# A change to a kernel

A Trainium2 kernel in raw Bass. Each change is traced through the code before it is run; then its result is given, and at the end why.

## The inputs

From the reference program:

~~~python
D_MODEL = 1024
BATCH = 1
SEQ = 128
DEPTH = 2
DEC_BATCH = 1
DEC_SEQ = 512
PAST_LEN = 128
GRID_W = 64
N_EVEN = (DEPTH + 1) // 2
N_ODD = DEPTH // 2
EPS = 1e-6
Q_BLOCK = 128
ROPE_BASE = 10000.0
B_HEADS = 8
B_KV_HEADS = 2
B_HEAD_DIM = 64
A_HEADS = 4
A_QK_DIM = 64
A_V_DIM = 128
A_CHUNK = 64
EVEN_IN = B_HEADS * B_HEAD_DIM + 2 * B_KV_HEADS * B_HEAD_DIM + A_HEADS * (2 * A_QK_DIM + 2 * A_V_DIM) + 4 * A_HEADS
EVEN_MIX = B_HEADS * B_HEAD_DIM + A_HEADS * A_V_DIM
C_HEADS = 8
C_Q_LORA = 384
C_KV_LORA = 256
C_NOPE = 64
C_ROPE = 32
C_V = 64
D_RNN = 512
RG_BLOCKS = 8
RG_BW = D_RNN // RG_BLOCKS
RG_C = 8.0
CONV_W = 4
CONV_LEFT = 2
ODD_IN = C_Q_LORA + C_KV_LORA + C_ROPE + 2 * D_RNN
ODD_MIX = C_HEADS * C_V + D_RNN
N_EXPERTS = 16
EXPERT_FF = 512
EC_CAPACITY = 2
kernel_name = 'hybrid_diffusion_prefix_step'
~~~

The reference program's inputs, by name, type and shape:

~~~text
x_prompt: float32 [1, 128, 1024]
x_sample: float32 [1, 512, 1024]
state_mlstm_C: float32 [1, 1, 2, 4, 64, 128]
state_mlstm_n: float32 [1, 1, 2, 4, 64]
state_mlstm_m: float32 [1, 1, 2, 4]
cache_gqa_k: float32 [1, 1, 128, 2, 64]
cache_gqa_v: float32 [1, 1, 128, 2, 64]
cache_mla_ckv: float32 [1, 1, 128, 256]
cache_mla_krope: float32 [1, 1, 128, 32]
state_rglru_h: float32 [1, 1, 2, 512]
c: float32 [1, 1024]
c_ctx: float32 [1024]
norm1_w: float32 [2, 1024]
norm2_w: float32 [2, 1024]
final_norm_w: float32 [1024]
ada_w: float32 [2, 1024, 6144]
ada_b: float32 [2, 6144]
ev_w_in: float32 [1, 1024, 2320]
ev_w_out: float32 [1, 1024, 1024]
gqa_q_norm: float32 [1, 64]
gqa_k_norm: float32 [1, 64]
mlstm_gate_b: float32 [1, 16]
mlstm_norm_w: float32 [1, 512]
od_w_in: float32 [1, 1024, 1696]
od_w_out: float32 [1, 1024, 1024]
mla_q_norm: float32 [1, 384]
mla_kv_norm: float32 [1, 256]
mla_w_uq: float32 [1, 384, 768]
mla_w_ukv: float32 [1, 256, 1024]
rg_conv_w: float32 [1, 4, 512]
rg_conv_b: float32 [1, 512]
rg_wa: float32 [1, 2, 8, 64, 64]
rg_ba: float32 [1, 2, 512]
rg_wx: float32 [1, 2, 8, 64, 64]
rg_bx: float32 [1, 2, 512]
rg_lambda: float32 [1, 2, 512]
router_w: float32 [2, 1024, 16]
exp_w_gate: float32 [2, 16, 1024, 512]
exp_w_up: float32 [2, 16, 1024, 512]
exp_w_down: float32 [2, 16, 512, 1024]
~~~

## The kernel

This version passes the check below. Parts that the changes do not touch are left out, as marked.

~~~python
import itertools
import math
from contextlib import ExitStack
import concourse.bass as bass
from concourse import mybir
F32 = mybir.dt.float32
F32R = mybir.dt.float32r
U32 = mybir.dt.uint32
I32 = mybir.dt.int32
BF16 = mybir.dt.bfloat16
ALU = mybir.AluOpType
ACT = mybir.ActivationFunctionType
AX = mybir.AxisListType
P = 128
D = 1024
KD = D // P
# ... lines 17 to 37 left out
NE, FF = 16, 512
CAPS, CAPP = NS * 2 // NE, NP * 2 // NE
CAP = CAPS + CAPP
FB = FF // P
# ... lines 42 to 53 left out
class Carve:
    def __init__(self, ap, at=0):
        self.ap, self.at = ap, at
    def __call__(self, *dims):
# ... lines 58 to 67 left out
        return a.rearrange(spec, **{k: v for k, v in zip(names[1:], dims[1:])})
def build(nc, A, O):
    ctx = ExitStack()
    with ctx:
# ... lines 72 to 99 left out
        psum = ctx.enter_context(nc.psum_tensor("psum", [P, 8, 512], F32))
        def bank(n, w=512):
# ... lines 102 to 147 left out
        GR = 52
# ... lines 149 to 200 left out
        def front():
            s = {n: sem("f0_" + n) for n in ("consts", "cin", "silu", "fixed", "ada", "row_act", "row_dve", "modT", "modcol", "recip", "diag", "tmp", "tmpa", "xhigh",
                                             "gb", "ssq", "root", "own", "mown", "turned", "mm", "act", "dve",
                                             "used", "rows", "stored0", "stored1", "bias0", "bias1", "xlow", "whigh", "wlow", "zero", "m0", "tabs", "late", "ones",
# ... lines 205 to 214 left out
            ROWS = 5 * KD
# ... lines 216 to 227 left out
            plan = [("rows", 0), ("xs", 0), ("modcols", 0), ("turn", 0), ("split", 0), ("xs", 1), ("apply", 0), ("turn", 1), ("unit", 0), ("xs", 2), ("apply", 1),
# ... lines 229 to 262 left out
            with nc.Block("front") as block:
                @block.sync
                def _(sp):
# ... lines 266 to 301 left out
                    for p, (c, k) in enumerate(pieces):
# ... lines 303 to 315 left out
                        if p % KD == 3 and p > KD:
                            sp.wait_ge(s["rows"], p // KD)
# ... lines 318 to 321 left out
                    sp.wait_ge(s["rows"], len(pieces) // KD)
# ... lines 323 to 332 left out
                def _(pe):
# ... lines 334 to 369 left out
                    def piece(n):
# ... lines 371 to 375 left out
                        if k == 0 and n >= 2 * KD:
                            pe.wait_ge(s["rows"], n // KD - 1)
# ... lines 378 to 445 left out
                def _(act):
# ... lines 447 to 499 left out
                    for what, n in plan:
                        if what == "rows":
# ... lines 502 to 537 left out
                def _(dve):
# ... lines 539 to 583 left out
                    def gate(step):
                        both = ((slice(0, 20), P - 1), (slice(32, GR), 0))
                        if step == 1:
                            dve.wait_ge(s["zero"], 1)
                            dve.wait_ge(s["gT"], 1)
                            for q, _ in both:
                                dve.tensor_copy(g_f[q], psum[q, 4, P:2 * P]).then_inc(s["gL"], 1)
                            for q, _ in both:
# ... lines 592 to 605 left out
                            for q, e in both:
# ... lines 607 to 616 left out
                            dve.sem_inc(s["S"], 1)
                        elif step == 3:
# ... lines 619 to 622 left out
                            for q, e in both:
# ... lines 624 to 631 left out
                            for q, e in both:
# ... lines 633 to 677 left out
                    for what, n in plan:
                        if what == "rows":
# ... lines 680 to 709 left out
                        elif what == "piece" and n % KD == KD - 1:
# ... lines 711 to 714 left out
                            dve.sem_inc(s["rows"], 1)
# ... lines 716 to 737 left out
        def mlstm():
            s = {n: sem("ml_" + n) for n in ("kw", "upd", "carry", "qw", "qt", "qc", "ow",
                                             "mask", "E", "st", "W", "inter", "out", "own", "dn", "fwd", "both", "sq", "root",
                                             "last_root", "halves", "ready", "turned", "copied", "h")}
# ... lines 742 to 763 left out
            with nc.Block("mlstm") as block:
                @block.gpsimd
                def _(pool):
# ... lines 767 to 775 left out
                    both = (slice(0, 64), slice(64, P))
                    def key_halves(g):
                        own, other = both[g], both[1 - g]
# ... lines 779 to 788 left out
                def _(pe):
# ... lines 790 to 807 left out
                    def bounds(i, d):
# ... lines 809 to 811 left out
                        pe.matmul(bank(2 + d).rearrange("p (i n) -> p i n", i=4), identb[:, :], maskb[:, d, :].unsqueeze(1).to_broadcast([P, 4, P]),
                                  start=True, stop=False, skip_group_check=True)
                        for n in range(4):
                            r, j = n // 2, n % 2
                            mm = pe.matmul(psum[:, 2 + d, n * P:(n + 1) * P], pick[0:64 + GR, 32 * d + AH * t + 2 * j + r:32 * d + AH * t + 2 * j + r + 1].to_broadcast([64 + GR, P]), nm_r[0:64 + GR, :],
                                           start=False, stop=(n == 3), skip_group_check=True)
# ... lines 818 to 827 left out
                    def from_state(i, d):
                        t = order[i]
                        for j in range(2):
                            for r in range(2):
                                pe.matmul(psum[:, 4 + 2 * d + r, j * 129:(j + 1) * 129], mq1[r * 64:r * 64 + 64, d, j, t * P:(t + 1) * P],
                                          state(d, turn_of(d, t))[r * 64:r * 64 + 64, j, :], start=(j == 0), stop=False, skip_group_check=True)
                    def from_tile(i, d):
                        t = order[i]
                        pe.wait_ge(s["W"], 2 * i + d + 1)
                        for j in range(2):
                            for r in range(2):
                                mm = pe.matmul(psum[:, 4 + 2 * d + r, j * 129:(j + 1) * 129], E[:, i % 2, d, 2 * r + j, :],
                                               values_of(t)[:, 2 * j + r, :], start=(t == PT and j == 0), stop=(j == 1), skip_group_check=True)
                        mm.then_inc(s["out"], 1)
                    def turn(n):
                        t = order[n]
                        pe.wait_ge(s["ready"], n + 1)
# ... lines 845 to 856 left out
                    for i, t in enumerate(order):
# ... lines 858 to 868 left out
                        if i:
                            pe.wait_ge(s["both"], i)
# ... lines 871 to 878 left out
                def _(act):
# ... lines 880 to 895 left out
                    def squares(i):
                        act.wait_ge(s["both"], i + 1)
# ... lines 898 to 925 left out
                def _(dve):
# ... lines 927 to 965 left out
                    def backward(i):
# ... lines 967 to 975 left out
                        ins.then_inc(s["both"], 1)
# ... lines 977 to 982 left out
                    def gated(n):
# ... lines 984 to 988 left out
                        ins.then_inc(s["ready"], 1)
# ... lines 990 to 1021 left out
        def attention(name, heads, scale, q_of, k_of, v_of, slots, tmp, extra=None, short=0):
# ... lines 1023 to 1038 left out
            def rows(u):
# ... lines 1040 to 1050 left out
            with nc.Block(name) as block:
# ... lines 1052 to 1144 left out
                def _(act):
                    if "scalar" in extra:
                        extra["scalar"](act)
                    for i in range(N + NB - 1):
# ... lines 1149 to 1155 left out
                        if i < N:
# ... lines 1157 to 1159 left out
                            act.activation(rows(i), scores(i), ACT.Exp, bias=nb[:, i % NB:i % NB + 1], scale=scale,
# ... lines 1161 to 1219 left out
        EXPERT_ORDER = [(0, 0), (1, 0)]
# ... lines 1221 to 1223 left out
        PLACE_OF = {w: m for m, w in enumerate(EXPERT_ORDER)}
# ... lines 1225 to 1228 left out
        SLOT_AT = [("ring", 4 * 4096), ("ring", 5 * 4096), ("extra", 0), ("proj", PROJ_SLOT), ("ring", 2 * 4096), ("ring", 0), ("ring", 3 * 4096), ("ring", 4096),
                   ("xT", 0), ("xT", 4096), ("hold", 0)]
        NSLOT = len(SLOT_AT)
        AT_ONCE = 4
        LAST_SLOTS = (2, 7, 3, 8)
        wraw = [nc.alloc_sbuf_tensor_at(f"wraw{i}", [P, 4096], F32, offset=place[n] + 4 * at) for i, (n, at) in enumerate(SLOT_AT)]
        PARTS = 4
        SLOT_OF = [m % NSLOT for m in range(3 * NE - 4)] + list(LAST_SLOTS)
        FREED_BY = [max([x for x in range(m) if SLOT_OF[x] == SLOT_OF[m]], default=None) for m in range(3 * NE)]
        def load_piece(sp, l, m, i, ready):
# ... lines 1239 to 1244 left out
            sp.dma_start(wraw[SLOT_OF[m]][:, i * w:(i + 1) * w], piece).then_inc(ready[SLOT_OF[m]], 16)
        def load_weights(sp, l, m, ready):
            for i in range(PARTS):
                load_piece(sp, l, m, i, ready)
        def landed(m):
            return 16 * PARTS * SLOT_OF[:m + 1].count(SLOT_OF[m])
# ... lines 1251 to 1253 left out
        PICK = projf[:, EXPERT_TOP - FB * CAP:EXPERT_TOP]
        chan = Carve(projf, 800)(5, KD)
        scale_of, shift_of = chan[:, 0:2], chan[:, 2:4]
        def out_and_route(l, early, ready, following, x_in, final_w=None):
# ... lines 1258 to 1323 left out
            ROWS, AT, ROUNDS = (B0 + NE, NE), (0, CAPS), (CAPS // 8, CAPP // 8)
# ... lines 1325 to 1328 left out
            def choose(dve, own, c):
                a, rows = aff[c], ROWS[c]
                for r in range(ROUNDS[c]):
                    at = AT[c] + 8 * r
                    v8 = vals[0:rows, at:at + 8]
                    own.link(dve.max(v8, a))
                    own.link(dve.max_index(iu[0:rows, at:at + 8], v8, a))
# ... lines 1336 to 1345 left out
            def sync_after(sp, selected):
                sp.wait_ge(s["lg"], TILES)
                sp.wait_ge(s["st"], 16 * ST)
                load_weights(sp, l, AT_ONCE + 4, ready)
                sp.wait_ge(selected, 1)
                load_weights(sp, l, AT_ONCE + 5, ready)
# ... lines 1352 to 1354 left out
                load_weights(sp, l, AT_ONCE + 6, ready)
# ... lines 1356 to 1421 left out
            then = experts(l, ready, routed, following, x_in, final_w)
            with nc.Block(f"out_{l}") as block:
                @block.sync
                def _(sp):
# ... lines 1426 to 1431 left out
                    with nc.allow_non_contiguous_dma(reason="64-byte rows"):
# ... lines 1433 to 1437 left out
                    for m in range(AT_ONCE):
                        load_weights(sp, l, m, ready)
# ... lines 1440 to 1449 left out
                    for k in range(KD):
# ... lines 1451 to 1454 left out
                        for m in range(2):
                            load_piece(sp, l, AT_ONCE + 2 * (k // PARTS) + m, k % PARTS, ready)
# ... lines 1457 to 1669 left out
        def experts(l, ready, routed, following, x_in, final_w=None):
# ... lines 1671 to 1679 left out
            xgT, hidT_even = cs(2, KD, CAP), cs(FB, CAP)
            hidT = (hidT_even, hid[:, 0:FB * CAP].rearrange("p (f c) -> p f c", c=CAP))
            sgT = sg[:, 0:FB * CAP]
            WT = 64
# ... lines 1684 to 1691 left out
            def hidden_banks(e):
                return (5, 3) if e % 2 else (2, 6)
            def down_banks(e):
                return (4, 7) if e < NE - 1 else (2, 6)
            def sync(sp):
# ... lines 1697 to 1703 left out
                for m in range(NSLOT, M):
                    sp.wait_ge(s["mm"], FREED_BY[m] + 1)
                    load_weights(sp, l, m, ready)
                if following:
                    following["sync_last"](sp, s["mm"])
                sp.wait_ge(s["mm"], PLACE_OF[1, NE - 1] + 1)
                sp.dma_start(ids[0:CAP, :], A["token_ids"].to_broadcast([CAP, NT])).then_inc(s["ids"], 16)
                if final_w:
                    sp.dma_start(projf[:, D:2 * D], A["final_norm_w"].rearrange("(a n) -> a n", a=1).to_broadcast([P, D])).then_inc(final_w, 16)
                sp.wait_ge(s["sc"], 16 * (NE - 1))
                for t in range(TILES):
                    sp.dma_start(xr[:, t, :], x_rows[t * P:(t + 1) * P, :]).then_inc(x_in[t], 16)
            def gpsimd(pool):
                def gather(e):
                    if e >= 3:
                        pool.wait_ge(s["xT"], 2 * e)
                    pool.indirect_dma_start(xg[0:CAP, e % 2, :], None, xm_rows,
                                            bass.IndirectOffsetOnAxis(ap=idx[:, e:e + 1], axis=0)).then_inc(s[f"gat{e % 2}"], 16)
                def scatter(e):
                    pool.wait_ge(s["ys"], e + 1)
                    pool.indirect_dma_start(x_rows, bass.IndirectOffsetOnAxis(ap=idx[:, e:e + 1], axis=0), ye[0:CAP, :], None,
                                            compute_op=ALU.add).then_inc(s["sc"], 16)
                routed["pool_samples"](pool)
                pool.indirect_dma_start(xg[0:CAPS, 1, :], None, xm_rows[0:NS, :],
                                        bass.IndirectOffsetOnAxis(ap=idx[0:CAPS, 1:2], axis=0)).then_inc(s["gat1"], 16)
                routed["pool_prompts"](pool)
                gather(2)
                routed["pool_rows"](pool)
                for e in range(NE):
                    if 1 <= e < NE - 2:
                        gather(e + 2)
                    if e:
                        scatter(e - 1)
                if following:
                    following["gpsimd_last"](pool)
                pool.wait_ge(s["sc"], 16 * (NE - 1))
            def tensor(pe):
                def turn_rows(e, rows):
                    for h in range(2):
                        for k in range(4):
                            mm = pe.transpose(bank(h)[:, k * CAP + rows.start:k * CAP + rows.stop], xg[rows, e % 2, 4 * h + k::KD], ident[rows, rows])
                        mm.then_inc(s["xT"], 1)
                def turn(e):
                    pe.wait_ge(s[f"gat{e % 2}"], 16 * ((e - 1) // 2 + 1))
                    pe.wait_ge(s["xca"], e + 1)
                    pe.wait_ge(s["xcd"], e + 1)
                    turn_rows(e, slice(0, CAP))
                def samples(b, xs, pair, first, last):
                    for q in range(4):
                        mm = pe.matmul(psum[quad(q, 32), b, :], xs[:, quad(q % 2, 32)], pair[q // 2], start=first, stop=last)
                    return mm
                def prompts(b, xs, pair, first, last):
                    for q in range(4):
                        mm = pe.matmul(psum[quad(q, CAPP), b, 0:QP], xs[:, CAPS:CAP], pair[q // 2][:, q % 2 * QP:(q % 2 + 1) * QP],
                                       start=first, stop=last)
                    return mm
                def first_hidden():
                    pe.wait_ge(s["selc"], 1)
                    for k in range(4):
                        mm = pe.transpose(bank(k // 2)[:, k % 2 * P:(k % 2 + 1) * P], picked_s[:, k, :], ident[:, :])
                    mm.then_inc(s["xT"], 2)
                    for m in (0, 1):
                        pe.wait_ge(ready[m], landed(m))
                    pairs = [[wraw[m][:, k * 512:(k + 1) * 512] for m in (0, 1)] for k in range(KD)]
                    for n, k in enumerate((0, 4, 1, 5, 2, 6, 3, 7)):
                        if n < 3:
                            pe.wait_ge(s["xk"], n + 1)
                        elif n == 3:
                            pe.wait_ge(s["xca"], 1)
                        elif n == 4:
                            pe.wait_ge(s["xcd"], 1)
                        if n == 2:
                            routed["tensor_chosen"](pe)
                        if n == 5:
                            routed["tensor_prompts"](pe, s["sel"])
                        if n == 7:
                            pe.wait_ge(s["selc"], 2)
                            for j in range(2):
                                mm = pe.transpose(bank(j)[:, 0:P], picked_p[:, j, :], ident[:, :])
                            mm.then_inc(s["xT"], 2)
                        samples(2, xgT[:, 0, k, :], pairs[k], n == 0, n == KD - 1)
                    pe.wait_ge(s["xca"], 2)
                    pe.wait_ge(s["xcd"], 2)
                    for k in range(KD):
                        if k == 4:
                            pe.wait_ge(s["gat1"], 16)
# ... lines 1790 to 1814 stand in the diff
                        mm = pe.transpose(bank(6)[:, f * CAP:(f + 1) * CAP], hid[0:CAP, f * P:(f + 1) * P], ident[0:CAP, 0:CAP])
                    mm.then_inc(s["hT"], 1)
                def down(e):
                    m = PLACE_OF[2, e]
                    if e:
                        pe.wait_ge(s["hid"], e + 1)
                    else:
                        pe.wait_ge(s["hs"], 4)
                    if 0 < e < NE - 1:
                        pe.wait_ge(s["ys"], e)
                    pe.wait_ge(ready[SLOT_OF[m]], landed(m))
                    b, bp = down_banks(e)
                    for f in range(FB):
                        pair = [wraw[SLOT_OF[m]][:, f * D + c * 512:f * D + (c + 1) * 512] for c in range(2)]
                        samples(b, hidT[e % 2][:, f, :], pair, f == 0, f == FB - 1)
                        mm = prompts(bp, hidT[e % 2][:, f, :], pair, f == 0, f == FB - 1)
                    mm.then_inc(s["mm"], 1)
                routed["tensor_choice"](pe, s["sel"])
                first_hidden()
                for e in range(1, NE):
                    into_hidden(e, 0)
                    if e == 1:
                        turn_first_hidden()
                    elif e < NE - 1:
                        turn(e + 1)
                    into_hidden(e, 1)
                    if e == 1:
                        turn(2)
                    down(e - 1)
                if following:
                    following["tensor_last"](pe)
                down(NE - 1)
                keep_busy(pe, 30 if following else 18, 5)
            def scalar(act):
                def modulate(e, conds):
                    for k in range(4):
                        for c in conds:
                            lo, hi = ((0, CAPS), (CAPS, CAP))[c]
                            ins = act.activation(xgT[:, e % 2, k, lo:hi], bank(0)[:, k * CAP + lo:k * CAP + hi], ACT.Identity,
                                                 scale=scale_of[:, c, k:k + 1], bias=shift_of[:, c, k:k + 1])
                    ins.then_inc(s["xca"], 1)
                def modulate_picked(k):
                    return act.activation(xgT[:, 0, k, 0:CAPS], bank(0)[:, k % 4 * P + k // 4 * CAPS:k % 4 * P + (k // 4 + 1) * CAPS], ACT.Identity,
                                          scale=scale_of[:, 0, k:k + 1], bias=shift_of[:, 0, k:k + 1])
                def modulate_prompts(k):
                    return act.activation(xgT[:, :, k, CAPS:CAP], bank(0)[:, 16 * k:16 * k + 2 * CAPP].rearrange("p (e n) -> p e n", e=2), ACT.Identity,
                                          scale=scale_of[:, 1, k:k + 1], bias=shift_of[:, 1, k:k + 1])
                def turned_rows(e):
                    act.wait_ge(s["xT"], 2 * e + 3)
                    if e >= 2:
                        act.wait_ge(s["mm"], PLACE_OF[1, e - 2] + 1)
                    modulate(e, (0, 1) if e > 1 else (0,))
                def turned_first_hidden():
# ... lines 1868 to 1874 stand in the diff
                    act.wait_ge(s["mm"], PLACE_OF[1, 0] + 1)
                    b, bp = FIRST_BANKS
                    act.activation(sg[S2, 0:FF], psum[0:CAPS, b, :], ACT.Silu).then_inc(s["hs"], 1)
                    for q in range(2):
                        act.activation(sg[quad(2 + q, CAPP), FF:FF + QP], psum[quad(q, CAPP), bp, 0:QP], ACT.Silu).then_inc(s["hs"], 1)
                routed["scalar_prompts"](act)
                act.wait_ge(s["sel"], 1)
                act.activation(picked_s, bank(1).rearrange("p (k d) -> p k d", k=4), ACT.Copy).then_inc(s["selc"], 1)
                act.wait_ge(s["xT"], 2)
                for k in (0, 4, 1):
                    modulate_picked(k).then_inc(s["xk"], 1)
                modulate_picked(5).then_inc(s["xca"], 1)
                act.wait_ge(s["sel"], 2)
                act.activation(picked_p, bank(3)[:, 0:256].rearrange("p (k d) -> p k d", k=2), ACT.Copy).then_inc(s["selc"], 1)
                act.wait_ge(s["xT"], 4)
                for k in (0, 2, 4):
                    modulate_prompts(k)
                modulate_prompts(6).then_inc(s["xca"], 1)
                turned_rows(1)
                gate_first_hidden()
                turned_first_hidden()
                for e in range(1, NE):
                    if e + 1 < NE:
                        turned_rows(e + 1)
                    gate_hidden(e)
                def result_high(c):
                    part = slice(c * 512, (c + 1) * 512)
                    act.wait_ge(s["last"], 3 * (c + 1))
                    act.activation(y_high[0:CAP, part], y_last[0:CAP, part], ACT.Copy).then_inc(s["lasthigh"], 1)
                if following:
                    following["scalar_last"](act, s["mm"], result_high)
                else:
                    for c in range(2):
                        result_high(c)
            def vector(dve, own):
                def modulate(e, conds):
                    for k in range(4, KD):
                        for c in conds:
                            lo, hi = ((0, CAPS), (CAPS, CAP))[c]
                            at = (k - 4) * CAP
                            ins = dve.tensor_scalar(xgT[:, e % 2, k, lo:hi], bank(1)[:, at + lo:at + hi], scale_of[:, c, k:k + 1], shift_of[:, c, k:k + 1],
                                                    ALU.mult, ALU.add)
                    ins.then_inc(s["xcd"], 1)
                def modulate_picked(k):
                    return dve.tensor_scalar(xgT[:, 0, k, 0:CAPS], bank(1)[:, (k % 4 - 2) * P + k // 4 * CAPS:(k % 4 - 2) * P + (k // 4 + 1) * CAPS], scale_of[:, 0, k:k + 1], shift_of[:, 0, k:k + 1],
                                             ALU.mult, ALU.add)
                def modulate_prompts(k):
                    return dve.tensor_scalar(xgT[:, :, k, CAPS:CAP], bank(1)[:, 16 * (k - 1):16 * (k - 1) + 2 * CAPP].rearrange("p (e n) -> p e n", e=2),
                                             scale_of[:, 1, k:k + 1], shift_of[:, 1, k:k + 1], ALU.mult, ALU.add)
                def turned_rows(e):
                    dve.wait_ge(s["xT"], 2 * e + 4)
                    if e >= 2:
                        dve.wait_ge(s["mm"], PLACE_OF[1, e - 2] + 1)
                    modulate(e, (0, 1) if e > 1 else (0,))
                def hidden(e):
                    if e == 1:
                        dve.wait_ge(s["hT"], 1)
                    else:
                        dve.wait_ge(s["mm"], PLACE_OF[2, e - 2] + 1)
                    dve.wait_ge(s["hs"], 4 + e)
                    dve.tensor_tensor(hidT[e % 2], sgT.rearrange("p (f c) -> p f c", c=CAP), bank(hidden_banks(e)[1], FB * CAP).rearrange("p (f c) -> p f c", c=CAP),
                                      ALU.mult).then_inc(s["hid"], 1)
                def first_hidden():
                    dve.wait_ge(s["hs"], 1)
                    b, bp = FIRST_BANKS
                    dve.tensor_tensor(hid[0:CAPS, :], sg[S2, 0:FF], psum[S2, b, :], ALU.mult)
                    dve.wait_ge(s["hs"], 3)
                    for q in range(2):
                        ins = dve.tensor_tensor(hid[CAPS:CAP, q * QP:(q + 1) * QP], sg[quad(2 + q, CAPP), FF:FF + QP], psum[quad(2 + q, CAPP), bp, 0:QP], ALU.mult)
                    ins.then_inc(s["hid"], 1)
                def weigh_sample(e, y, c):
                    rows = slice(c * CAPS, (c + 1) * CAPS)
                    return dve.scalar_tensor_tensor(out=y[0:CAPS, c * 512:(c + 1) * 512], in0=psum[rows, down_banks(e)[0], :], scalar=gd[rows, 0, e:e + 1], in1=g2s[rows, :],
                                                    op0=ALU.mult, op1=ALU.mult)
                def weigh_prompt(e, y, q):
                    rows = quad(q, CAPP)
                    return dve.scalar_tensor_tensor(out=y[CAPS:CAP, q * QP:(q + 1) * QP], in0=psum[rows, down_banks(e)[1], 0:QP],
                                                    scalar=gd[rows, 1, e:e + 1], in1=g2p[rows, :], op0=ALU.mult, op1=ALU.mult)
                def weigh(e):
                    dve.wait_ge(s["mm"], PLACE_OF[2, e] + 1)
                    if e:
                        dve.wait_ge(s["sc"], 16 * e)
                    else:
                        dve.wait_ge(s["g2"], 16 * 6)
                        dve.wait_ge(s["copies"], 6)
                    for c in range(2):
                        weigh_sample(e, ye, c)
                    for q in range(4):
                        ins = weigh_prompt(e, ye, q)
                    ins.then_inc(s["ys"], 1)
                routed["vector_choice"](dve, own)
                dve.wait_ge(s["xT"], 2)
                for k in (2, 6, 3):
                    modulate_picked(k)
                modulate_picked(7).then_inc(s["xcd"], 1)
                routed["vector_chosen"](dve)
                dve.wait_ge(s["xT"], 4)
                for k in (1, 3, 5):
                    modulate_prompts(k)
                modulate_prompts(7).then_inc(s["xcd"], 1)
                for c in range(2):
                    dve.tensor_copy(gd[c * CAPS:(c + 1) * CAPS, 0, :], gate[0:CAPS, :]).then_inc(s["copies"], 1)
                for q in range(4):
                    dve.tensor_copy(gd[quad(q, CAPP), 1, :], gate[CAPS:CAP, :]).then_inc(s["copies"], 1)
                turned_rows(1)
                first_hidden()
                for e in range(1, NE):
                    if e + 1 < NE:
                        turned_rows(e + 1)
                    hidden(e)
                    weigh(e - 1)
                dve.tensor_copy(idf[0:CAP, :], idx[:, NE - 1:NE]).then_inc(s["copies"], 1)
                if following:
                    following["vector_before"](dve)
                dve.wait_ge(s["ids"], 16)
                dve.wait_ge(s["copies"], 7)
                dve.tensor_scalar(pick_last[0:CAP, :], ids[0:CAP, :], idf[0:CAP, :], None, ALU.is_equal)
                dve.wait_ge(s["mm"], M)
                for c in range(2):
                    for q in (2 * c, 2 * c + 1):
                        weigh_prompt(NE - 1, y_last, q).then_inc(s["last"], 1)
                    weigh_sample(NE - 1, y_last, c).then_inc(s["last"], 1)
                for c in range(2):
                    part = slice(c * 512, (c + 1) * 512)
                    dve.wait_ge(s["lasthigh"], c + 1)
                    dve.tensor_tensor(y_low[0:CAP, part], y_last[0:CAP, part], y_high[0:CAP, part], ALU.subtract)
                if following:
                    following["vector_after"](dve)
            return {"sync": sync, "gpsimd": gpsimd, "tensor": tensor, "scalar": scalar, "vector": vector}
        pc = Carve(projf)
        po = pc(TILES, ODD_TOK)
        XL = NT + 7
        XS, XPR = 2, NS + 5
        CW, CP = XPR + NP - XS + 1, XPR - XS
        xp = pc(4, XL)
        xg = pc(4, NT)
        rgbd_at = pc.at
        rgbd = pc(16, P)
        xc = [pc(CW)] + [xp[:, f, 0:CW] for f in range(3)]
        tabs_c, kr_rows = pc(ST, 2, CROPE), pc(CROPE)
        rgbd_low = Carve(proj_r, rgbd_at)(16, P)
        wkv = rgbd.rearrange("p a n -> p (a n)")
        wkn, wvc = (wkv[:, i * 1024:(i + 1) * 1024].rearrange("p (k n) -> p k n", k=2) for i in range(2))
# ... lines 2018 to 2036 left out
        ROWS = [("rg_conv_w", 16), ("rg_conv_b", 4), ("rg_ba", 8), ("rg_bx", 8), ("rg_lambda", 8), ("state_rglru_h", 8)]
        NROW = 5 * KD + sum(c for _, c in ROWS)
        row_at = dict(zip([nm for nm, _ in ROWS], itertools.accumulate([5 * KD] + [c for _, c in ROWS])))
# ... lines 2040 to 2051 left out
        def odd_weight(i):
# ... lines 2053 to 2056 left out
            else:
                pieces = [ring_r[:, at:at + (b - a) * n].rearrange("p (k n) -> p k n", n=n) for (a, b), at in zip(parts, high_at)]
            columns = [x[:, k, :] for x, (a, b) in zip(pieces, parts) for k in range(b - a)]
            return (cube(ringf, raw_at, n), list(zip(parts, pieces)), cube(ring_r, raw_at, n),
                    A["od_w_in"][0, :, c:c + n].rearrange("(k p) n -> p k n", p=P), columns)
        odd_w = [odd_weight(i) for i in range(len(ODD_CUTS))]
        def odd_ahead():
            s = {n: sem("n1a_" + n) for n in ("rows", "turnrows", "par", "own", "whigh", "w0", "w1", "w2")}
            def sync_first(sp):
                for cond in range(2):
                    sp.dma_start(prow[2 * KD * cond:2 * KD * (cond + 1), :], mod_rows[1, cond, 0:2 * D].rearrange("(k p) -> k p", p=P)).then_inc(s["rows"], 16)
                sp.dma_start(prow[4 * KD:5 * KD, :], A["norm1_w"][1].rearrange("(k p) -> k p", p=P)).then_inc(s["rows"], 16)
                for nm, c in ROWS:
                    a = A[nm]
                    names = {3: "a b (f p) -> (a b f) p", 2: "a (f p) -> (a f) p", 4: "a b c (f p) -> (a b c f) p"}[len(a.shape)]
                    sp.dma_start(prow[row_at[nm]:row_at[nm] + c, :], a.rearrange(names, p=P)).then_inc(s["rows"], 16)
# ... lines 2073 to 2076 left out
            def tensor_last(pe):
                pe.wait_ge(s["rows"], 16 * 9)
# ... lines 2079 to 2109 left out
        def odd_front(x_in):
# ... lines 2111 to 2163 left out
            with nc.Block("odd_front") as block:
# ... lines 2165 to 2610 left out
                def _(pool):
# ... lines 2612 to 2617 left out
                    for n in range(8):
                        pool.wait_ge(s["sg"], 2 * n + 2)
                        for (lo, w), at in zip(SPANS, (0, CP)):
# ... lines 2621 to 2712 left out
        ready = expert_semaphores(0)
        x_in = [sem(f"x1_in{t}") for t in range(TILES)]
        out_and_route(0, early, ready, odd_ahead(), x_in)
# ... lines 2716 to 2723 left out
        ready = expert_semaphores(1)
        x_in = [sem(f"x2_in{t}") for t in range(TILES)]
        final_w = sem("f_w")
        out_and_route(1, early, ready, None, x_in, final_w)
# ... lines 2728 to 2773 left out
~~~

## The check

Each version is built for the chip and then run in the instruction-level simulator with its race detector on. The run must end, and the outputs must be finite and agree with the reference within bounds. A version can fail by a data race, a semaphore race, a deadlock, NaN or inf, wrong values, a read of memory that it has not written, or a refusal by the build. The simulator fills memory that was never written with NaN and refuses most reads of bytes that still belong to an earlier tile. The race detector takes semaphore waits and drains, with what follows from them, as order. Queue order serves between TensorE's matmuls and transposes, except in the row-tile case below; on another engine it does not order a compute instruction's write after an earlier compute instruction's read, whatever the distance. It also counts as data races, when nothing orders them, two engines on one PSUM bank and 32-partition quadrant, reads included; two matmuls from different row tiles of one tiling mode into one bank and quadrant; and two Pool instructions in which different Q7 cores both read or both write the same 16 partitions, the cores being counted from each operand's start partition. A wait on an engine's compute instruction covers its earlier compute instructions. Most reads of SBUF or PSUM bytes last written under another tensor's name are refused, padding included.

## Change 1, to the kernel above

~~~diff
--- before.py
+++ after.py
@@ -1790,25 +1790,21 @@
                             turn_rows(1, slice(0, CAPS))
                         mm = prompts(4, xgT[:, 0, k, :], pairs[k], k == 0, k == KD - 1)
                     mm.then_inc(s["mm"], 2)
-                def into_hidden(e, h):
-                    both = (PLACE_OF[0, e], PLACE_OF[1, e])
-                    if h == 0:
+                def into_hidden(e, n):
+                    m, b = PLACE_OF[n, e], hidden_banks(e)[n]
+                    if n == 0:
                         pe.wait_ge(s["xca"], e + 2)
                         pe.wait_ge(s["xcd"], e + 2)
                         if e >= 2:
                             pe.wait_ge(s["hid"], e - 1)
-                        for m in both:
-                            pe.wait_ge(ready[SLOT_OF[m]], landed(m))
-                    for k in range(4 * h, 4 * h + 4):
-                        rows = xgT[:, e % 2, k, :]
-                        for m, b in zip(both, hidden_banks(e)):
-                            for f in range(FB):
-                                for c in range(0, P, WT):
-                                    at = k * 512 + f * P + c
-                                    mm = pe.matmul(psum[c:c + WT, b, f * CAP:(f + 1) * CAP], wraw[SLOT_OF[m]][:, at:at + WT], rows,
-                                                   start=(k == 0 and f == 0), stop=(k == KD - 1), skip_group_check=True)
-                    if h:
-                        mm.then_inc(s["mm"], 2)
+                    pe.wait_ge(ready[SLOT_OF[m]], landed(m))
+                    for k in range(KD):
+                        for f in range(FB):
+                            for c in range(0, P, WT):
+                                at = k * 512 + f * P + c
+                                mm = pe.matmul(psum[c:c + WT, b, f * CAP:(f + 1) * CAP], wraw[SLOT_OF[m]][:, at:at + WT], xgT[:, e % 2, k, :],
+                                               start=(k == 0 and f == 0), stop=(k == KD - 1), skip_group_check=True)
+                    mm.then_inc(s["mm"], 1)
                 def turn_first_hidden():
                     pe.wait_ge(s["hid"], 1)
                     for f in range(FB):
@@ -1868,7 +1864,7 @@
                     act.wait_ge(s["hT"], 1)
                     act.activation(hidT[0], bank(6)[:, 0:FB * CAP].rearrange("p (k c) -> p k c", k=FB), ACT.Copy).then_inc(s["hs"], 1)
                 def gate_hidden(e):
-                    act.wait_ge(s["mm"], PLACE_OF[1, e] + 1)
+                    act.wait_ge(s["mm"], PLACE_OF[0, e] + 1)
                     act.wait_ge(s["hid"], e)
                     act.activation(sgT, bank(hidden_banks(e)[0], FB * CAP), ACT.Silu).then_inc(s["hs"], 1)
                 def gate_first_hidden():
~~~

### Trace

1. Hunks in order.
   - `into_hidden(e, h)` becomes `into_hidden(e, n)`. The split by halves of `k`, with both weight matrices in each call, becomes one call per matrix. It touches banks `hidden_banks(e)[n]`, waits on `ready`, `xca`, `xcd` and `hid`, and the `mm` increments: `+2` once becomes `+1` per call.
   - `gate_hidden(e)` on ScalarE changes its wait from `mm >= PLACE_OF[1, e] + 1` to `mm >= PLACE_OF[0, e] + 1`. It touches `mm`, `hs`, `sgT` and bank `hidden_banks(e)[0]`.
   - The call sites are unchanged: `into_hidden(e, 0)`, a turn, `into_hidden(e, 1)`, then `down(e - 1)`.

2. Numbering of `mm`. Part of the construction of `EXPERT_ORDER` is left out. The visible increments fix the counts. The prompt matmuls of expert 0 give 2. Each trip then gives two hidden counts and one `down` count.
   - Before, trip 1 went 2 -> 4 (`into_hidden(1,1)`) -> 5 (`down(0)`).
   - Now it goes 2 -> 3 -> 4 -> 5.
   - `weigh` waits for `PLACE_OF[2, e] + 1` and `load_weights` uses `FREED_BY[m] + 1`. These fit places (0,e)=3e-1, (1,e)=3e, (2,e-1)=3e+1.
   - Trip 2: `into_hidden(2,0)` ends at 6, `into_hidden(2,1)` at 7, `down(1)` at 8. Trip 15 ends at 45, 46 and 47, and the last `down` gives 48.
   - The totals agree with `dve.wait_ge(s["mm"], M)` if M is 48, its definition being left out. No count is lost.

3. Does an early `mm` count free a weight slot too soon? The matrix at place 3e-1 is read only in `into_hidden(e, 0)`, and the count 3e arrives on that call's last matmul. The Trainium skill's TensorE page says matmuls complete in program order, so every earlier read of that slot is covered. `FREED_BY[m] + 1` therefore still waits for the last read.

4. Accumulation in PSUM. For `n` = 0, e = 2, the first matmul is `start` at `c` = 0, covering partitions 0 to 63 of bank 2. The second is `start` at `c` = 64, covering partitions 64 to 127. The later `f` regions find the bits clear and overwrite. The start clears act per bank and quadrant, so the two column tiles do not disturb each other. Bank 6 gets the same treatment in the second call. The turn between the calls writes banks 0 and 1 only, so no group is broken.

5. Are the inputs in place for the second call? `xca` and `xcd` are waited on at `n == 0` and `ready[SLOT_OF[m]]` in each call. `xgT[:, e % 2]` is overwritten by `modulate(e + 2)`, behind `mm >= PLACE_OF[1, e] + 1`, which is 3e+1. That count still comes from the end of `into_hidden(e, 1)`.

6. ScalarE reading early. For e = 2, `gate_hidden(2)` waits for `mm >= 6` and reads bank `hidden_banks(2)[0]` = 2. TensorE can then be in `turn(3)` (banks 0, 1), `into_hidden(2, 1)` (bank 6) or later work in other banks; `into_hidden(4, 0)`, which next writes bank 2, waits for `hid >= 3`. The banks differ, and the count 6 is on the last matmul into bank 2. `hid >= 2` keeps the write of `sgT` behind the DVE read in `hidden(1)`. The gate's own read is ordered.

7. The multiply that follows reads the second bank: `dve.tensor_tensor(hidT[e % 2], sgT..., bank(hidden_banks(e)[1], FB * CAP)...)`. What orders it after `into_hidden(e, 1)`? Its own waits are `mm >= PLACE_OF[2, e - 2] + 1` (or `hT >= 1` at e = 1) and `hs >= 4 + e`. Before the change, `hs` carried `mm >= 3e+1`, the end of both matrices. Now it carries only `mm >= 3e`.

8. First trip, e = 1, bank 3. On DVE `turned_rows(2)` precedes `hidden(1)` and waits for `xT >= 8`. The visible `xT` counts are 2 and 2 from expert 0, then two for expert 1, then two from `turn(2)`. `turn(2)` is issued after `into_hidden(1, 1)`. A wait on its second half covers TensorE's earlier instructions, so this trip is ordered by `xT`.

9. Trip e = 2, bank 6. TensorE issues `into_hidden(2, 0)`, then `turn(3)`, then `into_hidden(2, 1)`. On DVE:
   - `turned_rows(3)` waits for `xT >= 10`, reached by `turn(3)`, and for `mm >= PLACE_OF[1, 1] + 1` = 4. Both come before the second call.
   - `hidden(2)` waits for `mm >= PLACE_OF[2, 0] + 1` = 5, which is `down(0)` of the previous trip.
   - `hs >= 6` comes from `gate_hidden(2)`, which waited for `mm >= 6` and `hid >= 2`, and sits behind ScalarE's `turned_rows(3)` with `xT >= 9`.

   The matmuls into bank 6 reach `mm` = 7 only at their end. None of these waits reaches 7. The next DVE wait that would is `weigh(1)` at `mm >= 8`, issued after `hidden(2)`. So the DVE read of bank 6 and TensorE's writes to bank 6 are unordered, in all four quadrants. Nothing on the TensorE side orders them the other way, since `into_hidden(2, 1)` waits only on `ready` after the `n == 0` waits.

10. Middle and last trips. At e = 9 the DVE read of bank 3 waits for `mm >= 26` and, through `hs`, 27, while the writes end at 28. At e = 15 there is no `turned_rows`. `hs >= 19` carries `mm >= 45` and the writes end at 46. The same gap holds for every e from 2 to 15.

11. Deadlock: could the new counts starve anyone? Every awaited `mm` value is reached no later than before. `down(e - 1)` still waits for `hid >= e`, from `hidden(e - 1)`, whose inputs lie in the previous trip. No cycle appears.

12. Weighing. `gate_hidden`'s old wait also protected the DVE read of the second bank, and its replacement covers the first bank only. The first exposed access is `hidden(2)` reading bank 6 against `into_hidden(2, 1)`. Partial sums could also give wrong values, but the unordered pair exists on every schedule, and a detector that counts two engines on one bank and quadrant should report it first. The forecast is a data race on PSUM.

Verdict before the run: it fails with a data race (chance of passing: 3 in 100).

### Result

The version failed with a data race.

~~~text
PsumBankConflict: PSUM bank conflict (core 0): DVE READ(psum) and the earlier PE WRITE(psum) both use PSUM bank 6, partitions 0-31, and nothing orders them: the earlier instruction is PE instruction #2297 and engine DVE is only synchronized with PE instructions through #2252.
Prior Instruction I-5247 :  PE Matmult out=[dt.float32@psum_set+3232:[[4096, 64], [1, 80]]] in=[dt.float32@proj_set+4752:[[11620, 128], [1, 80]], dt.float32@wraw6_64_set+2816:[[4096, 128], [1, 64]]] start_tensor_calc=False stop_tensor_calc=False tile_size=(128, 64) tile_position=(0, 0) 
Current Instruction I-7966 : DVE TensorTensor wait:S[x0_hs]>=6 out=[dt.float32@proj_set+5632:[[11620, 128], [1, 320]]] in=[dt.float32@proj_set+3584:[[11620, 128], [1, 320]], dt.float32@psum_set+3072:[[4096, 128], [1, 320]]] op=AluOpType.mult  update:S[x0_hid]++1
~~~

## Trying a fix

Step 9 found this: the DVE read of bank 6 that waits for `x0_hs` at 6 is `hidden(2)`, unordered with PE #2297 in `into_hidden(2, 1)`. `hidden(e)` needs its own wait for `PLACE_OF[1, e] + 1`; the earlier gate wait can stay.

~~~diff
--- before.py
+++ after.py
@@ -1928,4 +1928,5 @@
                     else:
                         dve.wait_ge(s["mm"], PLACE_OF[2, e - 2] + 1)
+                    dve.wait_ge(s["mm"], PLACE_OF[1, e] + 1)
                     dve.wait_ge(s["hs"], 4 + e)
                     dve.tensor_tensor(hidT[e % 2], sgT.rearrange("p (f c) -> p f c", c=CAP), bank(hidden_banks(e)[1], FB * CAP).rearrange("p (f c) -> p f c", c=CAP),
~~~

At e = 2 the new wait asks for `mm` 7, the last matmul into bank 6, and the same arithmetic covers every trip from 1 to 15. TensorE reaches that count without needing `hidden(e)`, so no cycle appears. The writes two trips later stay behind `hid`. The remaining risk is a left-out hook that takes `mm` and relied on both counts arriving together; that seems small. Chance of passing: 92 in 100.

The patched version passed the check.

The run confirms the added wait under this check; the patched version was not run on a chip. It cures the fault: DVE now waits for the second product's last matmul, while ScalarE's early gate stays. What goes is only the unordered start of the multiply. The older `mm` wait in the `else` branch of `hidden(e)` is now redundant. At e = 1 the new one likely is too, given `xT`. No other printed place needs mending.

## Why change 1 failed

The deciding rule is the check's: two engines on one PSUM bank and quadrant, reads included, are a data race when nothing orders them. Before the change `hs` carried that order from `gate_hidden(e)`, whose wait for `PLACE_OF[1, e] + 1` covered both products.

A chip could be harmed too (not run). The Trainium skill's PSUM page says such an overlap raises `PSUM_COLLISION` and spoils reads, and the read could also take unfinished sums.

The trace in hindsight. The forecast was right, and by the real cause. Steps 7 and 9 decided it.

One step is false in a side remark. Step 11 says "`down(e - 1)` still waits for `hid >= e`". At e = 1 the call is `down(0)`, which takes `pe.wait_ge(s["hs"], 4)`. The finding does not rest on it.

Step 2 leans on left-out lines, the rest of `EXPERT_ORDER`. The printed `wraw6` agrees with place 6 for (1, 2), and the first report at `hs` >= 6 agrees with e = 1 being ordered. No run reported the gaps at e = 9 and e = 15 by themselves; the patched version passed with the wait added on each trip.

To carry over. When a fused product is split and one consumer's wait is lowered to the first part, list the other engines that got their order on the second part only through that consumer's semaphore, and check that each still has a wait reaching the last write of the bank it reads.
